# A change to a kernel

A Trainium2 kernel in raw Bass. Each change is traced through the code before it is run; then its result is given, and at the end why.

## The inputs

From the reference program:

~~~python
D_MODEL = 2048
BATCH = 1
SEQ = 256
DEPTH = 1
DEC_BATCH = 8
DEC_SEQ = 1
PAST_LEN = 2048
PAGE_SIZE = 128
D_CONV = D_MODEL // 2
CONV_W = 3
N_HEADS = 8
DK = D_MODEL // 32
DV = 2 * DK
QK_W = N_HEADS * 2 * DK
V_W = N_HEADS * DV
ROT_DIM = DK // 4
ROPE_THETA = 500000.0
N_MEM = 256
MEM_HEADS = 4
MEM_HD = D_MODEL // 8
CROSS_W = MEM_HEADS * MEM_HD
N_BRANCH = 3
N_KEYS = 128
N_EXPERTS = N_KEYS * N_KEYS
PEER_HEADS = 8
PEER_TOPK = 16
D_KEY = 256
Q_BLOCK = 128
PEER_BLOCK = 128
EPS = 1e-6
NEG_INF = -1e30
IN_WIDTHS = (D_CONV, D_CONV, D_CONV, QK_W, QK_W, V_W, CROSS_W, N_BRANCH * D_MODEL)
IN_COLS = sum(IN_WIDTHS)
SPLIT_POINTS = tuple(int(s) for s in np.cumsum(IN_WIDTHS)[:-1])
kernel_name = "hybrid_conv_diffattn_mem_peer_step"
~~~

The reference program's inputs, by name, type and shape:

~~~text
x_prompt: float32 [1, 256, 2048]
x_sample: float32 [8, 1, 2048]
mem_prompt: float32 [1, 256, 2048]
cache_k: float32 [1, 160, 128, 8, 128]
cache_v: float32 [1, 160, 128, 8, 128]
page_table: int32 [8, 16]
state_conv: float32 [1, 8, 2, 1024]
cache_mem_k: float32 [1, 8, 256, 4, 256]
cache_mem_v: float32 [1, 8, 256, 4, 256]
norm1_w: float32 [1, 2048]
w_in: float32 [1, 2048, 13312]
conv_w: float32 [1, 3, 1024]
q_norm_w: float32 [1, 64]
k_norm_w: float32 [1, 64]
lambda_q1: float32 [1, 64]
lambda_k1: float32 [1, 64]
lambda_q2: float32 [1, 64]
lambda_k2: float32 [1, 64]
subln_w: float32 [1, 128]
mem_norm_w: float32 [1, 2048]
w_mem_kv: float32 [1, 2048, 2048]
mq_norm_w: float32 [1, 256]
mk_norm_w: float32 [1, 256]
w_conv_out: float32 [1, 1024, 2048]
w_diff_out: float32 [1, 1024, 2048]
w_cross_out: float32 [1, 1024, 2048]
w_o: float32 [1, 2048, 2048]
norm2_w: float32 [1, 2048]
w_peer_q: float32 [1, 2048, 2048]
sub_keys: float32 [1, 2, 128, 128]
peer_u: float32 [1, 16384, 2048]
peer_v: float32 [1, 16384, 2048]
~~~

## The kernel

This version passes the check below. Parts that the changes do not touch are left out, as marked.

~~~python
from contextlib import ExitStack, contextmanager
import numpy as np
import concourse.bass as bass
from concourse import mybir
F32 = mybir.dt.float32
I32 = mybir.dt.int32
U32 = mybir.dt.uint32
ALU = mybir.AluOpType
ACT = mybir.ActivationFunctionType
X = mybir.AxisListType.X
ds = bass.ds
P = 128
D = 2048
KC = D // P
TP, TS = 256, 8
NT = TP + TS
DC = D // 2
BC = DC // P
HEADS, DK, DV = 8, 64, 128
MH, MD, NM = 4, 256, 256
PAGES, PAGE = 16, 128
POOL_PAGES = 160
NKEY, PH, TOPK = 128, 8, 16
EPS = 1e-6
NEG = -1e30
LAM_INIT = 0.2
BLK = 256
NR = 2
TILES = [(0, P), (P, P), (TP, TS)]
class Steps:
    def __init__(self, eng, sem):
        self.eng, self.sem, self.base, self.k = eng, sem, 0, 0
    def run(self, ins):
        ins.then_inc(self.sem, 1)
        self.k += 1
    def settle(self):
        self.eng.wait_ge(self.sem, self.base + self.k)
# ... lines 38 to 50 left out
def build(nc, A, O):
# ... lines 52 to 54 left out
    w_o = A["w_o"][0].rearrange("(k p) n -> p k n", p=P)
    w_pq = A["w_peer_q"][0].rearrange("(k p) n -> p k n", p=P)
# ... lines 57 to 67 left out
    with ctx:
# ... lines 69 to 72 left out
        ps = ctx.enter_context(nc.psum_tensor("ps", [P, 8, 512], F32))
        wring = sb("wring", [P, NR, KC, BLK])
        bregion = sb("bregion", [P, 4096])
        ring4 = sb("ring4", [P, 4, DC])
        hT = sb("hT", [P, KC, NT])
        conv = sb("conv", [P, 3 * BC, NT])
        rows = sb("rows", [P, 3, 4 * DC])
        mkv = sb("mkv", [P, 2, 2 * DC])
        S = sb("S", [P, TS, PAGES, 2 * HEADS])
# ... lines 82 to 85 left out
        merged = conv[:, BC:3 * BC, :]
        oT_mem, oT_diff = oreg[:, 0:BC, :], oreg[:, BC:2 * BC, :]
        oflat = oreg[:, :, :].rearrange("p a b -> p (a b)")
# ... lines 89 to 91 left out
        cflat = conv[:, :, :].rearrange("p a b -> p (a b)")
        whalf = wring[:, :, :, :].rearrange("p r (k two) n -> p r k (two n)", two=2)
        x_rows, h2_rows = rows[:, :, 0:D], rows[:, :, D:2 * D]
        cs_rows = Ad[:, :, :, :].rearrange("p a b c -> p (a b c)")
        n2_w, sk_rows = mkv[:, 0, :], mkv[:, 1, 0:2 * P].rearrange("p (c d) -> p c d", c=2)
        skT = mkv[:, 1, 2 * P:4 * P].rearrange("p (c d) -> p c d", c=2)
# ... lines 98 to 101 left out
        scores = cflat[:, 0:3 * 2 * PH * NKEY].rearrange("p (t n) -> p t n", t=3)
# ... lines 103 to 126 left out
        score_rest = cs_rows[:, 0:2 * NKEY].rearrange("p (c n) -> p c n", c=2)
        cand, cand_rest, hot = cs_rows[:, 256:512], cs_rows[:, 512:768], cs_rows[:, 512:1024]
        UR, ER = 4, 8
        w_slots = [wring[:, r].rearrange("p k n -> p (k n)")[:, h * D:(h + 1) * D] for r in range(NR) for h in range(2)]
        hflat = hT[:, :, :].rearrange("p k n -> p (k n)")
# ... lines 132 to 140 stand in the diff
        v_slots = late_slots + early_slots
        MEM_PAGES, VPAGES = 2 * TS, (2 + PAGES) * TS
        MEM_ROUNDS = MEM_PAGES // 4
# ... lines 144 to 148 left out
        ident = sb("ident", [P, P])
        ones = sb("ones", [P, P])
        cols = sb("cols", [P, 72])
# ... lines 152 to 156 left out
        zst = sb("zst", [P, 2, NT])
        stat = sb("stat", [P, 64])
        pt = sb("pt", [1, TS * PAGES], I32)
        Sm = sb("Sm", [P, TS, 2, MH])
        small = sb("small", [P, 5, P])
        head_rows, halves, half_rows = stat[:, 48:48 + HEADS], stat[:, 56:58], stat[:, 32:40]
        own_sum = mq_w[:, :]
        mask = small[:, 0:4, :].rearrange("p a b -> p (a b)").rearrange("p (t n) -> p t n", t=2)
# ... lines 165 to 171 stand in the diff
            gate_full gate_done y_full y_taken merge_ready x_again late_rows_in x1T_full h2T_taken
            sk_in sk_full sk_ready gate_in gate_out idx_ready sT_full sT_in u_used a_in a_out w_ready
            own_idx_ready own_gate_in own_gate_out own_a_in own_a_out own_w_ready spread_full spread_used y_part
            diag_ready v_used yo_full y_ready y_stored zero_ready dve_done act_done pool_done
            n2_in lam_pre lam_exp o_taken own_values_done
# ... lines 177 to 183 stand in the diff
        v_landed = [sem(f"v_landed{i}") for i in range(11)]
        qb_landed = [sem(f"qb_landed{i}") for i in range(2)]
        u_landed = [sem(f"u_landed{i}") for i in range(4)]
        e_landed = [sem(f"e_landed{i}") for i in range(ER)]
        G_QKV, G_CONV, G_MEM, G_GATE, G_O, G_PQ = 0, 16, 28, 36, 60, 68
        C_QKV, C_CONV, C_MEM, C_O, C_PQ = 0, 32, 56, 64, 80
# ... lines 190 to 207 stand in the diff
        def u_slot(g, j):
            return g * TOPK + j + dots_after(g, j - 1)
        def own_u_slot(b):
            return u_slot(OWN_HEAD + b // 4, 4 * (b % 4) + 3) + 1
        def v_slot(g, j):
            if g == 2 * PH - 1:
                return g * TOPK + TS + j // 2
            return g * TOPK + j + (TS if g >= PH else 0)
        def own_v_slot(b):
            return PH * TOPK + b
        def v_before(n):
            return max(0, (n - V_LEAD + 1) * (V_SLOTS - V_LEFT) // (U_SLOTS - V_LEAD))
# ... lines 220 to 223 left out
        selfA = small[:, 4, 64:128].rearrange("p (h b) -> p h b", h=HEADS)
        def first_unit(a):
# ... lines 226 to 231 stand in the diff
            sp.dma_start(x_rows[:, 0, :], A["x_prompt"][0, 0:P, :]).then_inc(s["x_in"], 16)
            sp.dma_start(x_rows[:, 1, :], A["x_prompt"][0, P:2 * P, :]).then_inc(s["x_in1"], 16)
            sp.dma_start(x_rows[0:TS, 2, :], A["x_sample"].rearrange("b t d -> (b t) d")).then_inc(s["x_in2"], 16)
            sp.dma_start(colrows[0:16, :], A["norm1_w"][0].rearrange("(k p) -> k p", p=P)).then_inc(s["cols_in"], 16)
            sp.dma_start(colrows[16:32, :], A["mem_norm_w"][0].rearrange("(k p) -> k p", p=P)).then_inc(s["cols_in"], 16)
            sp.dma_start(colrows[32:56, :], A["conv_w"][0].rearrange("w (k p) -> (w k) p", p=P)).then_inc(s["cols_in"], 16)
            sp.dma_start(colrows[56:72, :], A["norm2_w"][0].rearrange("(k p) -> k p", p=P)).then_inc(s["cols_in"], 16)
            def fetch(r, src, col):
                sp.dma_start(wring[:, r], src[:, :, ds(col, BLK)]).then_inc(w_landed[r], 16)
            def fetch_half(h, src, col, n=BC):
                sp.dma_start(whalf[:, h, 0:n], src[:, h * BC:h * BC + n, ds(col, 2 * BLK)]).then_inc(w_landed[h], 16)
            def stream_halves(n, src, col, h0, c0, chunks, part=BC):
# ... lines 244 to 246 left out
                if c0:
                    sp.wait_ge(s["chunk_full"], c0)
                fetch_half(1, src, col, part if c0 else BC)
                with sp.Fori(0, n - 1) as i:
                    sp.wait_ge(s["half_full"], i + (h0 + 1))
                    fetch_half(0, src, i * (2 * BLK) + (col + 2 * BLK), part)
                    sp.wait_ge(s["chunk_full"], i * chunks + (c0 + chunks))
# ... lines 254 to 257 left out
            def gate_weights(b, n, r, i=0):
                sp.wait_ge(s["y_full"], i * (2 * NR) + (16 * b + 2 * n - 2))
                fetch(r, w_in, i * (NR * BLK) + (gate_col[b] + n * BLK))
            def branch_weights(b, n, r, i=0):
                sp.dma_start(bwring[:, r], w_br[b][:, :, ds(i * (NR * BLK) + n * BLK, BLK)]).then_inc(bw_landed[r], 16)
            for b in range(3):
                if b == 0:
                    sp.wait_ge(s["half_full"], H_GATE)
                    fetch(0, w_in, gate_col[b])
                    sp.wait_ge(s["chunk_full"], C_O)
# ... lines 268 to 278 left out
            def late_query_weights(n):
                for t in range(2):
                    sp.dma_start(pq_late[:, t], w_pq[:, t * BC:(t + 1) * BC, n * BLK:(n + 1) * BLK]).then_inc(s["late_rows_in"], 16)
            for n in range(8):
                if n < NR:
                    sp.wait_ge(s["y_full"], 46 + 2 * n)
                else:
                    sp.wait_ge(s["chunk_full"], C_O + 2 * (n - NR) + 2)
                if n == 1:
                    sp.wait_ge(s["xT_kept"], 16)
# ... lines 289 to 309 stand in the diff
            sp.dma_start(O["y_prompt"][0, 0:P, :], x_rows[:, 0, :]).then_inc(s["y_stored"], 16)
            sp.wait_ge(s["y_ready"], 2)
            sp.dma_start(O["y_sample"].rearrange("b t d -> (b t) d"), x_rows[0:TS, 2, :]).then_inc(s["y_stored"], 16)
            for q in range(4):
                sp.wait_ge(s["y_part"], q + 1)
                sp.dma_start(O["y_prompt"][0, P:2 * P, q * 512:(q + 1) * 512], x_rows[:, 1, q * 512:(q + 1) * 512]).then_inc(s["y_stored"], 16)
            sp.wait_ge(s["y_stored"], 96)
        @block.gpsimd
        def _(pool):
            st = Steps(pool, s["pool_done"])
            pool.sem_inc(s["kpage_used"], 8)
            pool.sem_inc(s["u_used"], UR)
            pool.sem_inc(s["v_used"], ER)
            pool.sem_inc(s["token_done"], 2)
# ... lines 324 to 330 left out
            pool.dma_start(pt[:, :], A["page_table"].rearrange("(a b) n -> a (b n)", a=1)).then_inc(s["pt_in"], 16)
            st_rows = ring4[0:2 * TS, 0, :]
            pool.dma_start(st_rows, A["state_conv"][0].rearrange("b t c -> (b t) c")).then_inc(s["st_in"], 16)
            for dst, name in ((qn_w, "q_norm_w"), (kn_w, "k_norm_w"), (mq_w, "mq_norm_w"), (mk_w, "mk_norm_w")):
                pool.dma_start(dst[:, :], A[name][0:1, :].to_broadcast([P, dst.shape[1]])).then_inc(s["small_in"], 16)
            pool.dma_start(sub_w[:, :], A["subln_w"].rearrange("a p -> p a")).then_inc(s["small_in"], 16)
            for j, name in enumerate(("lambda_q1", "lambda_k1", "lambda_q2", "lambda_k2")):
                pool.dma_start(lam4[:, j, :], A[name][0:1, :].to_broadcast([P, DK])).then_inc(s["lam_in"], 16)
            pool.dma_start(h2_rows[:, 0:2, :], A["mem_prompt"][0].rearrange("(t p) d -> p t d", p=P)).then_inc(s["mem_in"], 16)
            pool.dma_start(rope[:, :, :], rope_tab).then_inc(s["rope_in"], 16)
            pool.wait_ge(s["xT_taken"], KC)
            pool.dma_start(xT_dram, xT[:, :, :].rearrange("p a b -> p (a b)")).then_inc(s["xT_kept"], 16)
            pool.wait_ge(s["q_ready"], 1)
            pool.dma_start(q_dram, rows[0:TS, 2, 0:DC]).then_inc(s["q_scratch"], 16)
            pool.wait_ge(s["q_scratch"], 16)
# ... lines 346 to 384 left out
            for c, (po, so) in ((1, ("k_prompt", "k_sample")), (2, ("v_prompt", "v_sample"))):
                pool.dma_start(O[po][0, 0].rearrange("(t p) h d -> p t (h d)", p=P),
                               rows[:, 0:2, c * DC:(c + 1) * DC]).then_inc(s["qk_stored"], 16)
                pool.dma_start(O[so][0].rearrange("b t h d -> (b t) (h d)"),
                               rows[0:TS, 2, c * DC:(c + 1) * DC]).then_inc(s["qk_stored"], 16)
            def load_page(p):
# ... lines 391 to 394 left out
                if p < MEM_PAGES:
                    src = cmem_v[p * P:(p + 1) * P, :]
                else:
                    page = pool.value_load(pt[0:1, p - MEM_PAGES:p - MEM_PAGES + 1], min_val=0, max_val=POOL_PAGES - 1)
                    src = cache_v[ds(page * PAGE, PAGE), :]
                pool.dma_start(v_slots[slot], src).then_inc(v_landed[slot], 16)
            pool.wait_ge(s["qk_stored"], 64)
            pool.wait_ge(s["self_in"], 1)
            pool.wait_ge(s["token_done"], 2 + 2 * TS - 1)
            for p in range(3):
                load_page(p)
            pool.wait_ge(s["cs_rows"], 1)
# ... lines 407 to 409 left out
            pool.dma_start(O["conv_sample"][0, :, 0, :], A["state_conv"][0, :, 1, :]).then_inc(s["conv_stored"], 16)
            pool.wait_ge(s["mk_ready"], 1)
            pool.wait_ge(s["chunk_taken"], C_O + 4)
# ... lines 413 to 415 left out
            pool.wait_ge(s["token_done"], 2 + 2 * TS)
# ... lines 417 to 429 left out
            pool.wait_ge(s["o_taken"], MH)
            pool.wait_ge(s["mkv_stored"], 32)
# ... lines 432 to 440 stand in the diff
            pool.wait_ge(s["conv_stored"], 48)
            pool.wait_ge(s["sub_scaled"], 1)
            pool.dma_start(n2_w, A["norm2_w"][0:1, :].to_broadcast([P, D])).then_inc(s["n2_in"], 16)
            pool.dma_start(sk_rows, A["sub_keys"][0].rearrange("c k d -> k c d")).then_inc(s["sk_in"], 16)
            def gather(table, dst, idx, landed):
                pool.sem_inc(s["gather_turn"], 1)
# ... lines 447 to 454 stand in the diff
                gather(peer_v, e_slots[n % ER], idx, e_landed[n % ER])
            def picks(g, j):
                return uidx[:, g % 4, j:j + 1]
# ... lines 458 to 464 stand in the diff
                    else:
                        m = v if v < own_v_slot(0) else v - TS
                        g, j = m // TOPK, m % TOPK
                        if g == 2 * PH - 1:
# ... lines 469 to 471 left out
            for g in range(2 * PH):
# ... lines 473 to 492 left out
            pool.wait_ge(s["qk_stored"], 64)
        @block.tensor
        def _(pe):
            mm = nc.tensor.matmul
# ... lines 497 to 505 left out
            def turn_x(t, k):
                first, n = TILES[t]
# ... lines 508 to 547 left out
            def chunk(r, c, n, rhs):
                pe.wait_ge(s["chunk_taken"], n + 1)
                for k in range(KC):
                    last = mm(ps[:, (2 * r + c) % 4, 0:NT], wring[:, r, k, c * P:(c + 1) * P], rhs[:, k, :], start=(k == 0), stop=(k == KC - 1))
                last.then_inc(s["chunk_full"], 1)
# ... lines 553 to 593 left out
            def turner(c0, m0):
                def turn(q, m):
                    pe.wait_ge(s["chunk_taken"], m + (c0 + 4 + 1))
                    pe.wait_ge(s["rows_taken"], m + (m0 + 1))
                    for t, (first, n) in enumerate(TILES):
                        last = nc.tensor.transpose(ps[0:n, 4 + q % 2, t * P:(t + 1) * P], zst[:, q % 2, first:first + n], ident[:, :])
                    last.then_inc(s["tr_full"], 1)
                return turn
# ... lines 602 to 693 left out
            def turn_back(a):
                pe.wait_ge(s["p_ready"], a + 1)
                p0, step = (1024, 256) if a < MH else (512, 512)
# ... lines 697 to 701 left out
            def outputs_of(a):
                pe.wait_ge(s["at_ready"], a + 1)
                v, col, n = (mkv, DC + a * MD, 2) if a < MH else (rows, 2 * DC + (a - MH) * DV, 1)
                for f in range(n):
                    for k in range(2):
                        first = 0 if a < MH else k * P
# ... lines 708 to 716 left out
            def value_round(n):
# ... lines 718 to 726 left out
                for q in range(2):
                    for p in pages:
                        g = p % 4
                        if p < MEM_PAGES:
                            w, first, final = Sm[:, p // 2, p % 2, :], True, True
                        else:
                            d = p - MEM_PAGES
                            w, first, final = Ad[:, d // PAGES, d % PAGES, :], n % 4 == 0, n % 4 == 3
# ... lines 735 to 787 left out
            for q in range(32):
                b, g, r, c = q // 16, q // 2, q // 2 % NR, q % 2
                if c == 0:
                    pe.wait_ge(w_landed[r], 16 * ((G_GATE + g) // NR + 1))
# ... lines 792 to 800 left out
            def branch(b, g0, n, operand, ready):
                with pe.Fori(0, n // NR) as i:
                    for r in range(NR):
                        g = g0 // NR + b * (8 // NR)
                        pe.wait_ge(w_landed[r], i * 16 + 16 * (G_GATE // NR + g + 1))
                        for c in range(2):
                            gate_chunk(b, r, c, i * (2 * NR) + (16 * b + 2 * g0 + 2 * r + c), operand, i * 16 + 16 * (g + 1), ready=ready)
            branch(2, 0, 8, oT_diff, "sub_scaled")
            pe.wait_ge(s["merge_ready"], 1)
            pe.wait_ge(s["sk_in"], 16)
# ... lines 811 to 857 stand in the diff
                for q in range(4):
                    last = mm(ps[0:n, 4 * (t % 2) + q, :], zero512[:, 0:n], zero512, start=start, stop=stop, skip_group_check=True)
                return last
            def add_rows(v, k, t, q_stop=False):
                pe.wait_ge(s["diag_ready"], k + 1)
                pe.wait_ge(e_landed[v % ER], 16 * (v // ER + 1))
                for q in range(4):
                    last = mm(ps[:, 4 * t + q, :], diag[:, k % 4, :], e_slots[v % ER][:, q * 512:(q + 1) * 512], start=False, stop=q_stop, skip_group_check=True)
# ... lines 866 to 880 left out
            for v in range(PH * TOPK):
                if v == TURN:
                    pe.wait_ge(s["sT_in"], 1)
                    nc.tensor.transpose(ps[:, 4, 0:TS], own_idx_f[0:TS, :], ident[0:TS, 0:TS])
                    nc.tensor.transpose(ps[:, 4, TS:2 * TS], gates[0:TS, 2, :], ident[0:TS, 0:TS]).then_inc(s["sT_full"], 1)
# ... lines 886 to 901 left out
        def _(act):
            st = Steps(act, s["act_done"])
            A_ = nc.scalar.activation
            act.sem_inc(s["chunk_taken"], 4)
# ... lines 906 to 910 left out
            def root(n, ap):
                act.wait_ge(s["sqrt_in"], n)
                st(A_(ap, ap, ACT.Sqrt))
                act.sem_inc(s["sqrt_out"], 1)
# ... lines 915 to 947 left out
                        act.sem_inc(s["chunk_taken"], 1)
            def to_rows(n_chunks, c0, m0, out, col, last=False):
# ... lines 950 to 952 left out
                with st.loop(n_chunks // 4, 12) as i:
                    first_rest(i + (c0 // 4 + 1), 0 if last else i * (2 * BLK) + here)
                    for q in range(4):
# ... lines 956 to 959 left out
                        act.sem_inc(s["chunk_taken"], 1)
                        act.wait_ge(s["tr_full"], i * 4 + (m0 + q + 1))
                        at = ds(i * (4 * P) + (col + q * P), P)
                        st.run(A_(out[:, 0:2, at], ps[:, 4 + q % 2, 0:2 * P].rearrange("p (t n) -> p t n", t=2), ACT.Copy))
                        st(A_(out[0:TS, 2, at], ps[0:TS, 4 + q % 2, 2 * P:3 * P], ACT.Copy))
                        act.sem_inc(s["rows_taken"], 1)
# ... lines 966 to 968 left out
            for n in range(8):
# ... lines 970 to 976 left out
                act.sem_inc(s["chunk_taken"], 1)
# ... lines 978 to 982 left out
                at = slice(DC + n * P, DC + (n + 1) * P)
                st.run(A_(rows[:, 0:2, at], ps[:, 4 + n % 2, 0:2 * P].rearrange("p (t n) -> p t n", t=2), ACT.Copy))
                st(A_(rows[0:TS, 2, at], ps[0:TS, 4 + n % 2, 2 * P:3 * P], ACT.Copy))
                act.sem_inc(s["rows_taken"], 1)
# ... lines 987 to 997 left out
                        act.sem_inc(s["chunk_taken"], 1)
# ... lines 999 to 1006 left out
                act.sem_inc(s["chunk_taken"], 1)
# ... lines 1008 to 1021 left out
            def exponentials(a):
                u = a % 2
                act.wait_ge(s["sm_ready"], a + 1)
                for n in range(2 if a < MH else 4):
                    keys = 256 if a < MH or n >= 2 else P
                    if a < MH:
                        dst, src, scale = temp[:, 1024 + n * 256:1024 + (n + 1) * 256], AREA[:, 1024 + n * 256:1024 + (n + 1) * 256], MD ** -0.5
                    else:
                        dst, scale = temp[:, 512 + n * 256:512 + n * 256 + keys], DK ** -0.5
                        src = dst
                    st.run(A_(dst, src, ACT.Exp, scale=scale, bias=stat[:, 16 * u + 4 + n:16 * u + 5 + n],
                              accum_out=stat[:, 16 * u + 8 + n:16 * u + 9 + n]))
# ... lines 1034 to 1075 left out
            def gates_of(first, n):
                with st.loop(n // 4, 4) as i:
                    for q in range(4):
                        act.wait_ge(s["gate_full"], i * 4 + (first + q + 1))
                        act.wait_ge(s["y_taken"], i * 4 + (first + q + 1))
                        st(A_(zst[:, q % 2, :], ps[:, q % 2, 0:NT], ACT.Sigmoid))
                        act.sem_inc(s["gate_done"], 1)
            gates_of(32, 16)
# ... lines 1084 to 1114 stand in the diff
                act.wait_ge(s["a_in"], g + 1)
                st(A_(act_g[:, g % 4, :], act_a[:, g % 4, :], ACT.Gelu))
                act.sem_inc(s["a_out"], 1)
            def winners(g):
                t, at = g // PH, slice(g % PH * TOPK, (g % PH + 1) * TOPK)
                act.wait_ge(s["gate_in"], g + 1)
                st(A_(win_v[:, t, at], shifted[:, at], ACT.Exp, scale=stat[:, t:t + 1]))
# ... lines 1122 to 1141 left out
            def diagonals(first, last):
                for v in range(first, last):
# ... lines 1144 to 1147 left out
            for g in range(2 * PH):
                diagonals(v, v_before(u_slot(g, TOPK - 1)))
                v = v_before(u_slot(g, TOPK - 1))
# ... lines 1151 to 1156 stand in the diff
                    diagonals(v, v_before(own_u_slot(TS - 1)))
                    v = v_before(own_u_slot(TS - 1))
# ... lines 1159 to 1161 left out
        def _(dve):
            st = Steps(dve, s["dve_done"])
            V = nc.vector
            TT, TSC, STT, CP, RED, REC = V.tensor_tensor, V.tensor_scalar, V.scalar_tensor_tensor, V.tensor_copy, V.tensor_reduce, V.reciprocal
            def signal(name, n=1):
                dve.sem_inc(s[name], n)
            def root(n):
                signal("sqrt_in")
                dve.wait_ge(s["sqrt_out"], n)
# ... lines 1171 to 1213 left out
            def rows_from(n_chunks, m0, out):
                with st.loop(n_chunks // 4, 8) as i:
                    for q in range(4):
                        dve.wait_ge(s["tr_full"], i * 4 + (m0 + q + 1))
                        at = ds(i * (4 * P) + q * P, P)
# ... lines 1219 to 1225 left out
            def row_norms(groups, area, n_root):
                sq3 = area[:, 0:3 * DC].rearrange("p (t n) -> p t n", t=3)
                at = 0
                spans = []
                for c, g, w, _ in groups:
                    part = rows[:, :, c:c + DC]
# ... lines 1232 to 1239 left out
                for (c, g, w, wt), r in zip(groups, spans):
                    part = rows[:, :, c:c + DC].rearrange("p t (g w) -> p t g w", w=w)
# ... lines 1242 to 1434 left out
            def normalise(a):
                u = a % 2
                dve.wait_ge(s["exp_ready"], a + 1)
                if a < MH:
                    st(REC(stat[:, 16 * u + 12:16 * u + 14], stat[:, 16 * u + 8:16 * u + 10]))
                    for t in range(2):
                        part = temp[:, 1024 + t * 256:1024 + (t + 1) * 256]
# ... lines 1442 to 1471 left out
            def keep_columns(q, m):
# ... lines 1473 to 1477 left out
                else:
                    own = oT_diff[:, :, TP + m - MEM_ROUNDS:TP + m - MEM_ROUNDS + 1]
# ... lines 1480 to 1490 left out
            def subln_factors(h0):
                part = sq_mkv[:, h0 * NT:(h0 + 4) * NT]
# ... lines 1493 to 1523 left out
            for q in range(6, 32):
# ... lines 1525 to 1548 left out
                if q == 30:
                    dve.wait_ge(s["sqrt_out"], 6)
# ... lines 1551 to 1559 left out
            with st.loop(4, 8) as i:
                for q in range(4):
                    dve.wait_ge(s["gate_done"], i * 4 + (32 + q + 3))
                    dve.wait_ge(s["y_full"], i * 4 + (32 + q + 1))
                    at = ds(i * (4 * NT) + (BC + q) * NT, NT)
                    st(TT(zst[:, q % 2, :], zst[:, q % 2, :], ps[:, 2, 0:NT], ALU.mult))
                    st(TT(cflat[:, at], cflat[:, at], zst[:, q % 2, :], ALU.add))
                    signal("y_taken")
            signal("merge_ready")
# ... lines 1569 to 1614 stand in the diff
            def halves_of(t, h):
                for c in range(2):
                    m = 2 * h + c
                    a = slice(m * TOPK, (m + 1) * TOPK)
                    yield top_v[:, t, a], top_i[:, t, a], scores[:, t, m * NKEY:(m + 1) * NKEY], score_rest[:, c, :]
            def find_eight(searches):
                for values, _, src, _ in searches:
                    st.run(V.max(values[:, 0:8], src))
                st.settle()
                for values, places, src, rest in searches:
                    st.run(V.max_index(places[:, 0:8], values[:, 0:8], src))
                    st.run(V.match_replace(rest, values[:, 0:8], src, -3e38))
                st.settle()
            def find_next_eight(searches):
                for values, _, _, rest in searches:
                    st.run(V.max(values[:, 8:16], rest))
                st.settle()
                for values, places, _, rest in searches:
# ... lines 1633 to 1642 stand in the diff
                a = 2 * h * TOPK
                v1, v2 = top_v[:, t, a:a + TOPK], top_v[:, t, a + TOPK:a + 2 * TOPK]
                st(TT(cand.rearrange("p (a b) -> p a b", a=TOPK), v1.unsqueeze(2).broadcast_to([P, TOPK, TOPK]),
                      v2.unsqueeze(1).broadcast_to([P, TOPK, TOPK]), ALU.add))
            def search_sums(t, h):
                at = slice(h * TOPK, (h + 1) * TOPK)
                search = [(win_v[:, t, at], win_p[:, t, at], cand, cand_rest)]
                find_eight(search)
                find_next_eight(search)
            def name_winners(t, h):
                at, a = slice(h * TOPK, (h + 1) * TOPK), 2 * h * TOPK
# ... lines 1654 to 1667 left out
            def name_next(g):
# ... lines 1669 to 1671 left out
                at = slice(h * TOPK, (h + 1) * TOPK)
                if t:
                    dve.wait_ge(s["gate_out"], g - PH + 1)
# ... lines 1675 to 1688 left out
            def weigh(g):
                t, at = g // PH, slice(g % PH * TOPK, (g % PH + 1) * TOPK)
# ... lines 1691 to 1720 left out
            for g in range(2 * PH):
                for j in range(TOPK):
                    dot(u_slot(g, j), h2_rows[:, g // PH, :], act_a[:, g % 4, j:j + 1])
                    if dots_after(g, j) > dots_after(g, j - 1):
# ... lines 1725 to 1731 stand in the diff
                        st.run(CP(sidx, ps[:, 4, 0:TS]))
# ... lines 1733 to 1739 stand in the diff
                            form_sums(t, h)
                        if j == first + 2:
                            search_sums(t, h)
                        if j == first + 3:
# ... lines 1744 to 1793 left out
def kernel(**inputs):
# ... lines 1795 to 1797 left out
    arrays, A, O = {}, {}, {}
    for name, a in list(inputs.items()) + [("rope_tab", rope_table())]:
        a = np.ascontiguousarray(a)
        arrays[f"in_{name}_dram"] = a
        A[name] = nc.dram_tensor(f"in_{name}_dram", a.shape, mybir.dt.from_np(a.dtype), kind="ExternalInput").ap()
    for name, shape in _OUTS:
        O[name] = nc.dram_tensor(f"out_{name}_dram", shape, F32, kind="ExternalOutput").ap()
# ... lines 1805 to 1807 left out
~~~

## The check

Each version is built for the chip and then run in the instruction-level simulator with its race detector on. The run must end, and the outputs must be finite and agree with the reference within bounds. A version can fail by a data race, a semaphore race, a deadlock, NaN or inf, wrong values, a read of memory that it has not written, or a refusal by the build. The simulator fills memory that was never written with NaN and refuses most reads of bytes that still belong to an earlier tile.

## Change 1, to the kernel above

~~~diff
--- before.py
+++ after.py
@@ -132,9 +132,8 @@
         u_slots = [mkv[:, 0, :], work, bregion[:, 0:D], bregion[:, D:2 * D]]
         late_h2 = rows[:, 1:3, D:2 * D]
         pq_late = late_h2.rearrange("p t (k n) -> p t k n", n=BLK)
-        pq_early = bregion[:, :].rearrange("p (k n) -> p k n", k=KC)
         pq_oreg = oflat[:, 0:2 * D].rearrange("p (k n) -> p k n", k=KC)
-        e_slots = [oflat[:, 0:D], oflat[:, D:2 * D]] + w_slots + [hflat[:, 0:D], hflat[:, D:2 * D]]
+        e_slots = [oflat[:, 0:D], oflat[:, D:2 * D]] + w_slots[2:4] + w_slots[0:2] + [hflat[:, 0:D], hflat[:, D:2 * D]]
         temp, own_heads = ring_flat[:, 0:D], ring_flat[:, D:D + DC]
         late_slots = [sq_mkv[:, n * DC:(n + 1) * DC] for n in range(4)]
         early_slots = [rows[:, 2, n * DC:(n + 1) * DC] for n in (0, 1, 3, 2)] + [ring_flat[:, D + DC:2 * D], work[:, 0:DC], work[:, DC:2 * DC]]
@@ -165,7 +164,7 @@
         Sm_f = Sm[:, :, :, :].rearrange("p a b c -> p (a b c)")
         names = """consts x_in x_in1 x_in2 x_factors x_clear xT_scaled mem_in cols_in st_in small_in lam_in rope_in pt_in x_ss xT_kept xT_back xT_full xT_taken
             cols_full st_full st_taken half_full chunk_full chunk_taken tr_full rows_taken
-            scores_clear q_ready qk_stored q_scratch kpage_used token_done conv_ready cs_full cs_rows
+            q_ready qk_stored q_scratch kpage_used token_done conv_ready cs_full cs_rows
             conv_stored sqrt_in sqrt_out mk_ready mkv_stored self_full self_in max_full max_diag mb_full
             exp_in exp_out sum_in sum_full a_ready tt_full qk_T s_full sm_ready exp_ready
             p_ready at_full at_ready o_full attn_done vpage_used vo_ready sub_in sub_full sub_scaled
@@ -177,7 +176,7 @@
             sums_masked sums_added columns_done columns_kept sub_taken gather_turn loop_turn""".split()
         s = {n: sem(n) for n in names}
         wq_landed = [sem(f"rest_and_pq_landed{i}") for i in range(NR)]
-        pq_landed = {0: wq_landed[0], 3: wq_landed[1]}
+        pq_landed = wq_landed[0]
         w_landed = [sem(f"w_landed{i}") for i in range(NR)]
         bw_landed = [sem(f"bw_landed{i}") for i in range(NR)]
         k_landed = [sem(f"k_landed{i}") for i in range(8)]
@@ -190,18 +189,26 @@
         H_CONV, H_MEM, H_GATE = 8, 14, 18
         SPLIT, RESTS = 4, 7 + 6
         R_QKV, R_O, R_PQ = 0, 32, 48
-        PQ_PARTS = [(0, 0, P), (1, 0, P), (0, P, NT), (1, P, NT)] + [(j, 0, NT) for j in range(2, KC)]
-        def parts_through(n):
-            return max(i + 1 for i, (j, _, _) in enumerate(PQ_PARTS) if j // 2 == n)
+        O_AGAIN = [7, 6, 5, 4, 3, 2, 1, 0]
+        STEPS = [("pq", j, 0, P) for j in range(4)]
+        STEPS += [("o", 2 * n + c, P, NT) for n in O_AGAIN for c in range(2)]
+        STEPS += [("pq", j, 0, NT) for j in (4, 5)] + [("pq", j, P, NT) for j in range(4)]
+        STEPS += [("pq", j, 0, NT) for j in range(6, KC)]
+        LAST_O = max(i for i, step in enumerate(STEPS) if step[0] == "o")
+        def done_through(kind, n):
+            return max(i + 1 for i, (what, j, _, _) in enumerate(STEPS) if what == kind and j // 2 == n)
+        def scored_through(t, h):
+            return max(i + 1 for i, (what, j, lo, hi) in enumerate(STEPS) if what == "pq" and j == 2 * h + 1 and lo <= TILES[t][0] < hi)
         def pq_block(n, k):
-            if n in (4, 7):
+            if n in (1, 4, 7):
                 return pq_late[:, k // BC, k % BC, :]
-            home = {0: pq_early, 1: wring[:, 0], 2: wring[:, 1], 3: pq_oreg, 5: wring[:, 0], 6: wring[:, 1]}[n]
+            home = {0: pq_oreg, 2: wring[:, 1], 3: wring[:, 0], 5: wring[:, 1], 6: wring[:, 0]}[n]
             return home[:, k, :]
         PICKS = 2 * PH * TOPK
         OWN_ROUTED, OWN_HEAD = 5, 7
+        SUMMED = 4
         U_SLOTS, V_SLOTS = PICKS + TS, PICKS + TS - PH
-        V_LEAD, V_LEFT = 34, 12
+        V_LEAD, V_LEFT = 46, 12
         def dots_after(g, j):
             m = g * TOPK + j + 1 - OWN_HEAD * TOPK
             return max(0, min(TS, m // 4))
@@ -226,6 +233,7 @@
             return 2 * a + 2
         ATTN = MH + HEADS
         AREA = ps[:, 3:6, :].rearrange("p a b -> p (a b)")
+        block_sums = small[:, 0, 0:3 * KC].rearrange("p (t m) -> p t m", t=3)
         block = ctx.enter_context(nc.Block())
         @block.sync
         def _(sp):
@@ -289,21 +297,25 @@
                     sp.dma_start(hflat, xT_dram).then_inc(s["xT_back"], 16)
                 fetch(n % NR, w_o, n * BLK)
                 if n == 2:
-                    sp.dma_start(pq_early, w_pq[:, :, 0:BLK]).then_inc(pq_landed[0], 16)
-                if n == 3:
-                    sp.dma_start(pq_oreg, w_pq[:, :, 3 * BLK:4 * BLK]).then_inc(pq_landed[3], 16)
+                    sp.dma_start(pq_oreg, w_pq[:, :, 0:BLK]).then_inc(pq_landed, 16)
                 if n == 4:
                     sp.wait_ge(s["qk_stored"], 64)
-                    late_query_weights(4)
-            for n in (1, 2):
-                sp.wait_ge(s["chunk_full"], C_O + 12 + 2 * n)
-                fetch(n - 1, w_pq, n * BLK)
-            for n in (5, 6):
-                sp.wait_ge(s["chunk_full"], C_PQ + parts_through(n - 4))
-                fetch(n - 5, w_pq, n * BLK)
-            sp.wait_ge(s["chunk_full"], C_PQ + parts_through(4))
+                    late_query_weights(1)
+            for n in (5, 4, 3, 2, 1, 0):
+                sp.wait_ge(s["chunk_full"], C_PQ + done_through("o", n + 2))
+                fetch(n % NR, w_o, n * BLK)
+            for n in (2, 3):
+                sp.wait_ge(s["chunk_full"], C_PQ + done_through("o", 3 - n))
+                fetch((n + 1) % NR, w_pq, n * BLK)
+            sp.wait_ge(s["chunk_full"], C_PQ + done_through("pq", 2))
+            fetch(1, w_pq, 5 * BLK)
+            sp.wait_ge(s["chunk_full"], C_PQ + done_through("pq", 1))
+            late_query_weights(4)
+            sp.wait_ge(s["chunk_full"], C_PQ + done_through("pq", 3))
+            fetch(0, w_pq, 6 * BLK)
+            sp.wait_ge(s["chunk_full"], C_PQ + done_through("pq", 4))
             late_query_weights(7)
-            sp.wait_ge(s["chunk_full"], C_PQ + parts_through(7))
+            sp.wait_ge(s["chunk_full"], C_PQ + done_through("pq", 7))
             sp.dma_start(h2_rows[:, 1, :], A["norm2_w"][0:1, :].to_broadcast([P, D])).then_inc(s["late_rows_in"], 16)
             sp.dma_start(h2_rows[0:TS, 2, :], A["norm2_w"][0:1, :].to_broadcast([TS, D])).then_inc(s["late_rows_in"], 16)
             sp.wait_ge(s["y_ready"], 1)
@@ -432,9 +444,8 @@
             for p in range(MEM_PAGES, VPAGES):
                 load_page(p)
             pool.wait_ge(s["attn_done"], 1)
-            pool.dma_start(x_rows[:, 0:2, :], A["x_prompt"][0].rearrange("(t p) d -> p t d", p=P)).then_inc(s["x_again"], 16)
+            pool.dma_start(x_rows[:, 0, :], A["x_prompt"][0, 0:P, :]).then_inc(s["x_again"], 16)
             pool.wait_ge(s["vpage_used"], VPAGES)
-            pool.dma_start(x_rows[0:TS, 2, :], A["x_sample"].rearrange("b t d -> (b t) d")).then_inc(s["x_again"], 16)
             st(nc.gpsimd.iota(iota_i, pattern=[[1, TOPK]], base=0, channel_multiplier=0))
             pool.sem_inc(s["consts"], 1)
             pool.wait_ge(s["mkv_stored"], 32)
@@ -447,8 +458,6 @@
                 nc.gpsimd.indirect_dma_start(dst, None, table, bass.IndirectOffsetOnAxis(ap=idx, axis=0)).then_inc(landed, 16)
             def gather_u(n, idx):
                 pool.wait_ge(s["u_used"], n + 1)
-                if n == 2:
-                    pool.wait_ge(s["chunk_full"], C_PQ + parts_through(0))
                 gather(peer_u, u_slots[n % UR], idx, u_landed[n % UR])
             def gather_v(n, idx):
                 pool.wait_ge(s["v_used"], n + 1)
@@ -458,7 +467,7 @@
             def gather_v_rows(first, last):
                 for v in range(first, last):
                     if v in (0, 2, 4, 6):
-                        pool.wait_ge(s["chunk_full"], C_PQ + parts_through((3, 5, 6, 7)[v // 2]))
+                        pool.wait_ge(s["chunk_full"], C_PQ + done_through("pq", (0, 5, 6, 7)[v // 2]))
                     if own_v_slot(0) <= v < own_v_slot(TS):
                         b = v - own_v_slot(0)
                         gather_v(v, sidx[:, b:b + 1])
@@ -811,47 +820,70 @@
             for c in range(2):
                 last = nc.tensor.transpose(ps[:, 6, c * P:(c + 1) * P], sk_rows[:, c, :], ident[:, :])
             last.then_inc(s["sk_full"], 1)
-            o_turn = turner(C_O, R_O)
+            def turn_first(j):
+                pe.wait_ge(s["chunk_taken"], C_O + 4 + j + 1)
+                pe.wait_ge(s["rows_taken"], R_O + j + 1)
+                nc.tensor.transpose(ps[:, 4 + j % 2, 0:P], zst[:, j % 2, 0:P], ident[:, :]).then_inc(s["tr_full"], 1)
             for j in range(KC):
                 if j % 2 == 0:
                     pe.wait_ge(w_landed[j // 2 % NR], 16 * (G_O // NR + j // 4 + 1))
-                chunk(j // 2 % NR, j % 2, C_O + j, merged)
+                pe.wait_ge(s["chunk_taken"], C_O + j + 1)
+                for k in range(KC):
+                    last = mm(ps[:, j % 4, 0:P], wring[:, j // 2 % NR, k, j % 2 * P:(j % 2 + 1) * P], merged[:, k, 0:P], start=(k == 0), stop=(k == KC - 1))
+                last.then_inc(s["chunk_full"], 1)
                 if j >= 1:
-                    o_turn((j - 1) % 4, j - 1)
+                    turn_first(j - 1)
             pe.wait_ge(s["sk_ready"], 1)
             def score(i):
-                j, lo, hi = PQ_PARTS[i]
+                what, j, lo, hi = STEPS[i]
                 pe.wait_ge(s["chunk_taken"], C_PQ + 4 + i + 1)
                 pe.wait_ge(s["rows_taken"], R_PQ + i + 1)
                 for t, (first, n) in enumerate(TILES):
                     if lo <= first < hi:
-                        last = mm(ps[0:n, 4 + i % 2, t * P:(t + 1) * P], zst[:, i % 2, first:first + n], skT[:, j % 2, :], start=True, stop=True)
+                        if what == "pq":
+                            last = mm(ps[0:n, 4 + i % 2, t * P:(t + 1) * P], zst[:, i % 2, first:first + n], skT[:, j % 2, :], start=True, stop=True)
+                        else:
+                            last = nc.tensor.transpose(ps[0:n, 4 + i % 2, t * P:(t + 1) * P], zst[:, i % 2, first:first + n], ident[:, :])
                 last.then_inc(s["tr_full"], 1)
-            for i, (j, lo, hi) in enumerate(PQ_PARTS):
+            def query_chunk(i, j, lo, hi):
                 b, c = j // 2, j % 2
-                if i == 0 or j >= 2 and c == 0:
-                    if b in (0, 3):
-                        pe.wait_ge(pq_landed[b], 16 * RESTS + 16)
-                    elif b in (4, 7):
-                        pe.wait_ge(s["late_rows_in"], 32 if b == 4 else 64)
+                if c == 0:
+                    if b == 0:
+                        pe.wait_ge(pq_landed, 16 * RESTS + 16)
+                    elif b in (1, 4, 7):
+                        pe.wait_ge(s["late_rows_in"], {1: 32, 4: 64, 7: 96}[b])
                     else:
-                        pe.wait_ge(w_landed[(b - 1) % 4], 16 * (G_PQ // NR + b // 4 + 1))
-                pe.wait_ge(s["chunk_taken"], C_PQ + i + 1)
+                        pe.wait_ge(w_landed[(b + 1) % NR if b < 4 else b % NR], 16 * (G_PQ // NR + {2: 4, 3: 4, 5: 5, 6: 5}[b]))
                 for k in range(KC):
                     if i == 0:
                         pe.wait_ge(s["h2T_taken"], k + 1)
                     if i == 0 and k == 4:
-                        o_turn((KC - 1) % 4, KC - 1)
+                        turn_first(KC - 1)
+                    if i == LAST_O + 1 and k in (0, 2 * O_AGAIN[-1] + 1):
+                        pe.wait_ge(s["chunk_taken"], C_PQ + 4 + LAST_O + (k > 0))
                     last = mm(ps[:, i % 4, lo:hi], pq_block(b, k)[:, c * P:(c + 1) * P], hT[:, k, lo:hi], start=(k == 0), stop=(k == KC - 1))
                 last.then_inc(s["chunk_full"], 1)
+            def output_chunk(i, j, lo, hi):
+                n, c = j // 2, j % 2
+                if c == 0 and n < 6:
+                    pe.wait_ge(w_landed[n % NR], 16 * (G_PQ // NR + (5 - n) // NR + 1))
+                for k in range(KC):
+                    mm(ps[:, i % 4, lo:hi], wring[:, n % NR, k, c * P:(c + 1) * P], merged[:, k, lo:hi], start=(k == 0), stop=False)
+                mm(ps[:, i % 4, lo:hi], ident[:, :], hT[:, j, lo:hi], start=False, stop=True).then_inc(s["chunk_full"], 1)
+            for i, (what, j, lo, hi) in enumerate(STEPS):
+                pe.wait_ge(s["chunk_taken"], C_PQ + i + 1)
+                if what == "pq":
+                    query_chunk(i, j, lo, hi)
+                else:
+                    output_chunk(i, j, lo, hi)
                 if i == 1:
                     score(0)
                     score(1)
                 if i >= 3:
                     score(i - 1)
-            score(len(PQ_PARTS) - 1)
-            pe.wait_ge(s["rows_taken"], R_PQ + 2 + len(PQ_PARTS))
-            pe.wait_ge(s["chunk_taken"], C_PQ + 4 + len(PQ_PARTS))
+            score(len(STEPS) - 1)
+            pe.wait_ge(s["rows_taken"], R_PQ + 2 + len(STEPS))
+            pe.wait_ge(s["chunk_taken"], C_PQ + 4 + len(STEPS))
             pe.wait_ge(s["zero_ready"], 1)
             def add_zero(t, start, stop):
                 n = TILES[t][1]
@@ -1084,31 +1116,38 @@
             for j in range(KC):
                 act.wait_ge(s["chunk_full"], C_O + j + 1)
                 act.wait_ge(s["rows_taken"], R_O + j + 1)
-                st(A_(zst[:, j % 2, :], ps[:, j % 4, 0:NT], ACT.Copy))
+                st(A_(zst[:, j % 2, 0:P], ps[:, j % 4, 0:P], ACT.Copy))
                 act.sem_inc(s["chunk_taken"], 1)
                 act.wait_ge(s["x1T_full"], j + 1)
-                st(A_(hT[:, j, :], hT[:, j, :], ACT.Copy, scale=cols[:, 56 + j:57 + j]))
+                st(A_(hT[:, j, 0:P], hT[:, j, 0:P], ACT.Copy, scale=cols[:, 56 + j:57 + j]))
                 act.sem_inc(s["h2T_taken"], 1)
-            root(7, stat[:, 0:3])
-            act.wait_ge(s["scores_clear"], 1)
+            root(7, stat[:, 0:1])
             def stage_part(i):
-                j, lo, hi = PQ_PARTS[i]
+                what, j, lo, hi = STEPS[i]
                 act.wait_ge(s["chunk_full"], C_PQ + i + 1)
-                st(A_(zst[:, i % 2, lo:hi], ps[:, i % 4, lo:hi], ACT.Copy))
+                st.run(A_(zst[:, i % 2, lo:hi], ps[:, i % 4, lo:hi], ACT.Copy))
+                if what == "o":
+                    st.run(A_(hT[:, j, lo:hi], ps[:, i % 4, lo:hi], ACT.Copy, scale=cols[:, 56 + j:57 + j]))
+                st.settle()
                 act.sem_inc(s["chunk_taken"], 1)
             def keep_scores(i):
-                j, lo, hi = PQ_PARTS[i]
+                what, j, lo, hi = STEPS[i]
                 act.wait_ge(s["tr_full"], R_PQ + i + 1)
                 for t, (first, n) in enumerate(TILES):
                     if lo <= first < hi:
-                        st.run(A_(scores[0:n, t, j * P:(j + 1) * P], ps[0:n, 4 + i % 2, t * P:(t + 1) * P], ACT.Copy))
+                        src = ps[0:n, 4 + i % 2, t * P:(t + 1) * P]
+                        if what == "pq":
+                            st.run(A_(scores[0:n, t, j * P:(j + 1) * P], src, ACT.Copy))
+                        else:
+                            st.run(A_(x_rows[0:n, t, j * P:(j + 1) * P], src, ACT.Copy))
+                            st.run(A_(small[0:n, t, :], src, ACT.Square, accum_out=block_sums[0:n, t, j:j + 1]))
                 st.settle()
                 act.sem_inc(s["rows_taken"], 1)
             stage_part(0)
             stage_part(1)
             keep_scores(0)
             keep_scores(1)
-            for i in range(2, len(PQ_PARTS)):
+            for i in range(2, len(STEPS)):
                 stage_part(i)
                 keep_scores(i)
             def activations(g):
@@ -1151,6 +1190,8 @@
                 activations(g)
                 if g + 1 < 2 * PH:
                     winners(g + 1)
+                if g == SUMMED:
+                    root(8, stat[:, 1:3])
                 if g == OWN_ROUTED:
                     own_winners()
                 if g == OWN_HEAD + 1:
@@ -1569,46 +1610,44 @@
             dve.wait_ge(s["sk_full"], 1)
             st(CP(skT, ps[:, 6, 0:2 * P].rearrange("p (c d) -> p c d", c=2)))
             signal("sk_ready")
-            dve.wait_ge(s["x_again"], 32)
+            dve.wait_ge(s["x_again"], 16)
             st.run(V.memset(zero512, 0.0))
             st.run(V.memset(wz, 0.0))
             dve.wait_ge(s["consts"], 3)
             st.run(CP(iota_f, iota_i))
-            block_sums = small[:, 0, 0:3 * KC].rearrange("p (t m) -> p t m", t=3)
             st(V.memset(block_sums, 1.0))
             signal("zero_ready")
             dve.wait_ge(s["xT_back"], 16)
             def add_columns(j):
                 dve.wait_ge(s["chunk_taken"], C_O + 4 + j + 1)
-                st(TT(hT[:, j, :], zst[:, j % 2, :], hT[:, j, :], ALU.add))
+                st(TT(hT[:, j, 0:P], zst[:, j % 2, 0:P], hT[:, j, 0:P], ALU.add))
                 signal("x1T_full")
             add_columns(0)
             for m in range(KC):
                 if m + 1 < KC:
                     add_columns(m + 1)
                 dve.wait_ge(s["tr_full"], R_O + m + 1)
-                at = slice(m * P, (m + 1) * P)
-                src = ps[:, 4 + m % 2, 0:2 * P].rearrange("p (t n) -> p t n", t=2)
-                own = ps[0:TS, 4 + m % 2, 2 * P:3 * P]
-                st.run(TT(rows[:, 0:2, at], src, rows[:, 0:2, at], ALU.add))
-                st(TT(rows[0:TS, 2, at], own, rows[0:TS, 2, at], ALU.add))
+                part = x_rows[:, 0, m * P:(m + 1) * P]
+                st(TT(part, ps[:, 4 + m % 2, 0:P], part, ALU.add))
                 signal("rows_taken")
-                for t, (_, n) in enumerate(TILES):
-                    part = x_rows[0:n, t, at]
-                    st.run(V.tensor_tensor_reduce(out=cflat[0:n, t * P:(t + 1) * P], in0=part, in1=part, scale=1.0, scalar=0.0,
-                                                  op0=ALU.mult, op1=ALU.add, accum_out=block_sums[0:n, t, m:m + 1]))
-                st.settle()
-            st(RED(stat[:, 0:3], block_sums, X, ALU.add))
-            st(TSC(stat[:, 0:3], stat[:, 0:3], 1.0 / D, EPS, ALU.mult, ALU.add))
-            signal("sqrt_in")
-            st(V.memset(scores[:, 2, :], 0.0))
-            signal("scores_clear")
+                st(V.tensor_tensor_reduce(out=cflat[:, 0:P], in0=part, in1=part, scale=1.0, scalar=0.0,
+                                          op0=ALU.mult, op1=ALU.add, accum_out=block_sums[:, 0, m:m + 1]))
+            def mean_squares(first, last):
+                st(RED(stat[:, first:last], block_sums[:, first:last, :], X, ALU.add))
+                st(TSC(stat[:, first:last], stat[:, first:last], 1.0 / D, EPS, ALU.mult, ALU.add))
+                signal("sqrt_in")
+            mean_squares(0, 1)
             dve.wait_ge(s["sqrt_out"], 7)
-            st(REC(stat[:, 0:3], stat[:, 0:3]))
+            st(REC(stat[:, 0:1], stat[:, 0:1]))
             dve.wait_ge(s["n2_in"], 16)
             st(STT(h2_rows[:, 0, :], x_rows[:, 0, :], stat[:, 0:1], n2_w, ALU.mult, ALU.mult))
+            def late_sums():
+                dve.wait_ge(s["rows_taken"], R_PQ + 2 + LAST_O + 1)
+                mean_squares(1, 3)
             def late_norms():
-                dve.wait_ge(s["late_rows_in"], 96)
+                dve.wait_ge(s["sqrt_out"], 8)
+                st(REC(stat[:, 1:3], stat[:, 1:3]))
+                dve.wait_ge(s["late_rows_in"], 128)
                 for t, (_, n) in list(enumerate(TILES))[1:]:
                     st.run(STT(h2_rows[0:n, t, :], x_rows[0:n, t, :], stat[0:n, t:t + 1], h2_rows[0:n, t, :], ALU.mult, ALU.mult))
                 st.settle()
@@ -1633,10 +1672,7 @@
                     st.run(V.max_index(places[:, 8:16], values[:, 8:16], rest))
                 st.settle()
             def search_halves(t, h):
-                if t == 0:
-                    dve.wait_ge(s["rows_taken"], R_PQ + 2 + 2 * h + (4 if h else 2))
-                else:
-                    dve.wait_ge(s["rows_taken"], R_PQ + 2 + len(PQ_PARTS))
+                dve.wait_ge(s["rows_taken"], R_PQ + 2 + (scored_through(0, h) if t == 0 else len(STEPS)))
                 find_eight(list(halves_of(t, h)))
             def form_sums(t, h):
                 find_next_eight(list(halves_of(t, h)))
@@ -1725,7 +1761,9 @@
                         own_dot(dots_after(g, j - 1))
                     if j == 0 and g == 2:
                         weigh(0)
-                    if j == 0 and g == 5:
+                    if j == 0 and g == SUMMED:
+                        late_sums()
+                    if j == 8 and g == SUMMED + 1:
                         late_norms()
                     if j == 0 and g == OWN_HEAD:
                         dve.wait_ge(s["sT_full"], 1)
@@ -1733,7 +1771,7 @@
                         st(CP(sgate, ps[:, 4, TS:2 * TS]))
                         signal("own_idx_ready")
                     if g + 1 < 2 * PH:
-                        t, h, first = (g + 1) // PH, (g + 1) % PH, 3 if g else 4
+                        t, h, first = (g + 1) // PH, (g + 1) % PH, {0: 4, 1: 9}.get(g, 3)
                         if j == first:
                             search_halves(t, h)
                         if j == first + 1:
~~~

### Trace

1. The hunks, in order.
- `pq_early` is dropped; `e_slots[2:4]` become `wring[:, 1]` and `e_slots[4:6]` become `wring[:, 0]`.
- `scores_clear` is removed; `pq_landed` is `wq_landed[0]`.
- `STEPS` has 36 entries: 0-3 pq j=0..3 on columns 0:128; 4-19 "o" on 128:264 with j=14,15,12,13,...,0,1; 20-21 pq 4,5; 22-25 pq 0..3 on 128:264; 26-35 pq 6..15. `LAST_O` is 19 and `V_LEAD` is 46.
- `block_sums` moves to the outer scope.
- SP: `w_o` blocks 5..0 are fetched again, and the pq blocks get new homes.
- Pool: only tile 0 of x is reloaded; the `gather_u` wait is removed; the `gather_v_rows` waits change.
- PE: first `w_o` pass on 0:128, `output_chunk`, `query_chunk`, and transposes in `score`.
- ACT: writes `hT`, `x_rows`, `small[:, t]` and `block_sums`; `root(8)` is added.
- DVE: tile 0 only, `late_sums`, `late_norms`, the `scores[:, 2]` memset is removed, and the search waits change.

2. Do the `w_landed` counts match? The last first-pass wait is `G_O // NR + j // 4 + 1` = 34, equal to `G_PQ // NR`.
- Refetches: n=5, 3, 1 take slot 1 to 35, 36, 37, and n=4, 2, 0 take slot 0 to the same values. PE waits `34 + (5 - n) // 2 + 1`, which gives 35, 35, 36, 36, 37, 37.
- pq 2 goes to slot 1 (38), pq 3 to slot 0 (38), pq 5 to slot 1 (39), pq 6 to slot 0 (39). These agree with `{2: 4, 3: 4, 5: 5, 6: 5}` and with `home`.
- Steps 4-7 use blocks 7 and 6, still resident in slots 1 and 0.

3. Is a slot refilled while PE reads it?
- n=5 waits `done_through("o", 7)` = 6, the end of slot 1's readers. n=0 waits block 2's end at 16.
- pq 2 waits 18 and pq 3 waits 20. The later waits are 22 (pq 5), 26 (late 4), 28 (pq 6), 30 (late 7) and 36, all rising.
- `late_rows_in` is 32 for steps 2 and 24, 64 for step 28, 96 for step 34, and 128 after the two norm rows. Each new pair is issued only after PE has passed the previous wait, so each value has one meaning.
- `pq_oreg` at n=2 follows `chunk_full >= C_O + 2`, which PE raises after `branch(2, ...)` has read `oT_diff`.

4. Can `scores` overwrite `merged` while it is still read? `merged` is `cflat[2112:6336]`; the tiles of `scores` start at 0, 2048 and 4096.
- Steps 0-3 write `cflat[0:512]`, below `merged`.
- The first write into tiles 1 and 2 is `keep_scores(20)`, behind `tr_full` of `score(20)`. The Trainium skill, "TensorE: Matmul & The Clock Gate", states that matmuls complete in program order, so step 19's reads have finished by then.
- DVE's scratch `cflat[:, 0:P]` lost the `scores_clear` wait. `root(7, ...)` waits `sqrt_in` 7, which `mean_squares(0, 1)` signals after the last reduce, and it precedes `keep_scores(0)`.

5. Without the memset, what do rows 8..127 of `scores[:, 2]` hold? They are `cflat[4096:6144]`, inside `merged`, which was written on all partitions and is finite where PE used it. The searches read written values there.

6. Is `hT[:, j, 128:264]` handled in order?
- It holds x from `xT_back`. DVE waits for that DMA, then signals `x1T_full`; ACT raises `h2T_taken`; PE waits for it at step 0.
- `output_chunk` adds it through `ident` with `start=False` after a `start=True` on the same columns, so it accumulates. ACT overwrites it only after `chunk_full`.
- `chunk_taken` stands at 84 + i + 1 once step i is staged. Step 20 waits 103 at k=0, covering steps through 18 (j=0), and 104 at k=1, covering step 19 (j=1).
- `stage_part(19)` needs `keep_scores(18)`, and `score(18)` is issued after chunk 19, before step 20. These waits form no cycle.

7. Are the PSUM banks and `zst` guarded?
- Bank i%4 waits `C_PQ + i + 1`, meaning step i-4 is staged. Bank 4+i%2 waits `R_PQ + i + 1`, meaning step i-2 is kept.
- The new PSUM readers are on ACT, and what the steps of `STEPS` themselves write to a bank is read by ACT alone.
- `zst[:, i % 2]` is rewritten after `keep_scores(i - 1)`, whose `tr_full` count includes `score(i - 2)`.
- ACT reading PSUM with a scale pointer or `accum_out`, and an fp32 transpose, are legal operands.

8. Who last used the bytes ACT now writes in `x_rows` tiles 1 and 2?
- The k store reads `rows[:, 0:2, DC:2*DC]`. SP waits `qk_stored` 64 before `late_query_weights(1)`, PE waits `late_rows_in` 32 at step 2, and ACT's first write comes at step 4.
- The value pages in `rows[:, 2]` were read by earlier PE matmuls.
- The 16 "o" steps cover every j, and DVE reads both tiles after `rows_taken >= 70`, the end of step 19.
- `x_again` receives one DMA and is waited at 16.

9. Are `block_sums` and `stat[:, 1:3]` ordered?
- The memset settles before `x1T_full`, which precedes ACT's `accum_out`. Rows 8 and up of tile 2 stay 1.0, so the root is finite.
- The Square outputs go to `small[:, 1]` and `small[:, 2]`, away from `small[:, 0, 0:48]`, with a settle per step.
- `late_sums` runs at g=4, j=0. `root(8)` follows `activations(4)` and `winners(5)`. The reciprocal comes at g=5, j=8.
- `winners` first reads `stat[:, 1]` for group 8, behind `gate_in` 9. `own_winners` follows `activations(5)`, behind `a_in` 6.
- The lines that signal `a_in` and define `diag` are left out.

10. Are the gather slots free?
- v=0 uses `oflat` after pq 0 ends at 24, v=2 uses `wring[:, 1]` after pq 5, v=4 uses `wring[:, 0]` after pq 6, and v=6 uses `hflat` after step 35.
- `bregion` no longer holds pq weights, so the removed `gather_u` wait had nothing left to guard.

11. Can the routing stall?
- `scored_through(0, h)` gives 2, 4, 22, 28, up to 36 for h=7, each the step that writes j=2h+1.
- After `root(7)`, the SP, PE and ACT chain over `STEPS` waits on nothing from DVE or Pool, so it runs to step 35.
- `v_before` is lower than before and meets the old value 244 at n=263, so the diagonals are asked for later.
- `TURN`, which must be reached before DVE's `sT_full` wait at g=7, is defined in lines left out.

12. Weighing. No printed line shows a fault: counts, slots and banks all agree. The riskiest new access is ACT's write of `scores` tiles 1 and 2 over `merged`, closed by `act.wait_ge(s["tr_full"], R_PQ + i + 1)` at step 20. The remaining doubt lies in unprinted aliases, `TURN` and the place of `a_in`. The version is expected to pass.

Verdict before the run: it passes the check (chance of passing: 66 in 100).

### Result

The version failed with a data race.

~~~text
RaceCondition: Single-core race (core 0)
WRITE(sb_ring4) without proper synchronization with prior op READ(sb_ring4) that updates e_landed6 to 32, but this WRITE only waited on e_landed6 >= 16.
Prior Instruction I-3808 :  PL DMACopy out=[dt.float32@sb_hT_set:[[4224, 128], [1, 2048]]] in=[dt.float32@in_peer_v_dram_set:[[2048, 16384], [1, 2048]], dt.int32@sb_ring4_set+2838:[[4096, 128], [1, 1]], R[Pool_last_index_3806]] queue=qPoolDynamic mode=Copy oob_is_err=True cce_op=AluOpType.bypass single_packet=False ant_dge_precooked=False  update:S[e_landed6]+=16
Current Instruction I-3855 :  PL TensorCopy wait:S[idx_ready]>=5 out=[dt.int32@sb_ring4_set+2824:[[4096, 128], [1, 16]]] in=[dt.int32@sb_ring4_set+1888:[[4096, 128], [1, 16]]]  update:S[pool_done]++1
~~~

## Trying a fix

The prior read is a gather of `peer_v` taking its index from element 2838; `e_landed6` reaching 32 makes it v=14, entry 14 of list 0. The Pool copy behind `idx_ready` 5 rewrites 2824..2839, likely `uidx[:, 0]` for g=4, since picks use `g % 4`. Pool learns of landings through `v_used`: issuing row n proves row n-8 used. By that chain list 0 needs 24 rows issued first. After `u_slot(3, 15)` = 63, `v_before` gives 30*244//230 = 31 with lead 34, but 18*244//218 = 20 with 46, where the `v_used` chain proves only rows 0..11. `V_LEAD` set this off. The copy is in left-out lines, so the schedule is the place: lead 40 gives 24*244//224 = 26. Groups 5, 6, 7 get 43, 61, 78 against 40, 56, 72; later ones have more room.

~~~diff
--- before.py
+++ after.py
@@ -209,5 +209,5 @@
         SUMMED = 4
         U_SLOTS, V_SLOTS = PICKS + TS, PICKS + TS - PH
-        V_LEAD, V_LEFT = 46, 12
+        V_LEAD, V_LEFT = 40, 12
         def dots_after(g, j):
             m = g * TOPK + j + 1 - OWN_HEAD * TOPK
~~~

With 26 rows issued before the copy for g=4, Pool has waited `v_used` 26, so rows 0..17 have landed and list 0 is free. The schedule stays between those of leads 34 and 46, and PE's `STEPS` wait for no value row, so a new deadlock is unlikely. The risks are `TURN` and the exact place of the copy, both left out, and a later race that this one hid. Chance of passing: 77 in 100.

The patched version passed the check.

The pass, not repeated on a chip, confirms that the changed lead set the race off, and cures it: gathers are issued early enough for existing waits to cover the index reads. That issuing row n proves row n-8 used rests on PE's left-out raise of `v_used`. The patch gives up six of the twelve slots added to `V_LEAD`. A wait on `v_used` before the copy would be another place; that copy is left out.

## Why change 1 failed

The deciding rule, from the race detector's message, is that a buffer of indices may be rewritten only after synchronization with the completion of each gather that reads it. Before the change, lead 34 supplied that order indirectly: `gather_v` waits `v_used >= n + 1`, and `add_rows` waits `e_landed` before PE consumes a row. The order holds by arithmetic margin, with no wait of its own. Nothing shown fixes when a gather reads its indices, so harm on a chip is unsettled.

The trace in hindsight. Step 11 tested `V_LEAD` only for stalls: "`v_before` is lower than before and meets the old value 244 at n=263, so the diagonals are asked for later." It did not ask what else relied on early v work. Step 10, "Are the gather slots free?", checked the destinations of the gathers and left out their index operand.

No step visited `picks`, whose `uidx[:, g % 4, j:j + 1]` is a ring of four groups, to be refilled for group 4 before `u_slot(4, 0)` = 64. Evaluating `v_before` at n=63 and 64 gives 20 and 21, against 31 and 32 before the change, while the `v_used` chain asks for 24. That was enough to raise the suspicion, although the copy and its waits are left out. Step 12 is therefore wrong in "The remaining doubt lies in unprinted aliases, `TURN` and the place of `a_in`" and in its forecast: `V_LEAD`, `v_before` and `g % 4` together point at the index ring, and the access that it called the riskiest is not the one that failed.

To carry over. When a constant delays a stream of indirect gathers, check the index buffer as well as the destinations: evaluate the schedule formula where the index ring first wraps, and confirm that a completion wait covers every gather that read the slot being refilled.
